# A change to a kernel

A Trainium2 kernel in raw Bass for eight cores. Each change is traced through the code before it is run; then its result is given, and at the end why.

## The inputs

From the reference program:

~~~python
D_MODEL = 2048
BATCH = 1
SEQ = 8192
DEPTH = 2
DEC_BATCH = 16
DEC_SEQ = 16
PAST_LEN = 1024
CHUNK = 64
N_MIXERS = 2
N_ATTN_LAYERS = (DEPTH + 1) // 2
N_CONV_LAYERS = DEPTH // 2
HEAD_DIM = 64
N_HEADS = D_MODEL // HEAD_DIM
N_KV_HEADS = 8
GROUP = N_HEADS // N_KV_HEADS
ATTN_WIDTH = N_HEADS * HEAD_DIM
KV_WIDTH = N_KV_HEADS * HEAD_DIM
WINDOW = 128
WIN_CHUNKS = WINDOW // CHUNK
ROT_DIM = HEAD_DIM // 4
ROPE_THETA = 500000.0
CONV_WIDTH = 31
CONV_CH = D_MODEL
LN_EPS = 1e-5
DEEPNORM_ALPHA = (2.0 * DEPTH) ** 0.25
DEEPNORM_BETA = (8.0 * DEPTH) ** -0.25
def setup_inputs(seed: int = 0) -> dict:
    key = jax.random.key(seed)
    ks = jax.random.split(key, 20)
    f32 = jnp.float32
    wc = min(WINDOW, PAST_LEN)
    nrm = lambda k, shape, s: jax.random.normal(k, shape, f32) * s
    return {
        'x_prompt': nrm(ks[0], (BATCH, SEQ, D_MODEL), 1.0),
        'x_sample': nrm(ks[1], (DEC_BATCH, DEC_SEQ, D_MODEL), 1.0),
        'cache_k': nrm(ks[2], (N_ATTN_LAYERS, DEC_BATCH, wc, N_KV_HEADS, HEAD_DIM), 1.0),
        'cache_v': nrm(ks[3], (N_ATTN_LAYERS, DEC_BATCH, wc, N_KV_HEADS, HEAD_DIM), 1.0),
        'state_conv': nrm(ks[4], (N_CONV_LAYERS, DEC_BATCH, CONV_WIDTH - 1, CONV_CH), 0.5),
        'attn_w_in': nrm(ks[5], (N_ATTN_LAYERS, D_MODEL, 2 * ATTN_WIDTH + 2 * KV_WIDTH), D_MODEL ** -0.5),
        'attn_sink': nrm(ks[6], (N_ATTN_LAYERS, N_HEADS), 0.5),
        'attn_w_out': nrm(ks[7], (N_ATTN_LAYERS, ATTN_WIDTH, D_MODEL), DEEPNORM_BETA * ATTN_WIDTH ** -0.5),
        'conv_w_in': nrm(ks[8], (N_CONV_LAYERS, D_MODEL, 3 * CONV_CH), D_MODEL ** -0.5),
        'conv_w_dw': nrm(ks[9], (N_CONV_LAYERS, CONV_WIDTH, CONV_CH), CONV_WIDTH ** -0.5),
        'conv_b_dw': nrm(ks[10], (N_CONV_LAYERS, CONV_CH), 0.02),
        'conv_ln_g': 1.0 + nrm(ks[11], (N_CONV_LAYERS, CONV_CH), 0.02),
        'conv_ln_b': nrm(ks[12], (N_CONV_LAYERS, CONV_CH), 0.02),
        'conv_w_out': nrm(ks[13], (N_CONV_LAYERS, CONV_CH, D_MODEL), DEEPNORM_BETA * CONV_CH ** -0.5),
        'post_ln_g': 1.0 + nrm(ks[14], (DEPTH, D_MODEL), 0.02),
        'post_ln_b': nrm(ks[15], (DEPTH, D_MODEL), 0.02),
    }
~~~

## The kernel

This version passes the check below. Parts that the changes do not touch are left out, as marked.

~~~python
import numpy as np
import concourse.bass as bass
import concourse.mybir as mybir
from concourse.bass_utils import run_bass_kernel_spmd
from contextlib import ExitStack
F32 = mybir.dt.float32
BF = mybir.dt.bfloat16
AF = mybir.ActivationFunctionType
OP = mybir.AluOpType
NCORES = 8
ALPHA = float((2.0 * 2) ** 0.25)
EPS = 1e-5
NEG = -30000.0
NSLOT = 1280
NU = 288
NC = 280
NE = 7
GATE_BLOCKS = ((128, 512), (640, 512), (1152, 128))
W_ORDER = (4, 5, 6, 0, 7, 1, 8, 2, 9, 3)
RANGES = ((0, 92), (92, 92), (184, 88))
TILES_C = [(i, i * 128 - 128, 128) for i in range(1, 10)]
TILES_E = [(0, 0), (0, 1), (1, 0), (1, 1), None, (2, 0), (2, 1), (3, 0), (3, 1)]
def conv_order(ct):
    if ct < 2:
        return [(p, r) for r in range(3) for p in "abg"]
    c = [("c", 4 * (ct - 2) + b) for b in range(4)]
    if ct == 15:
        d = [("c", 56 + b) for b in range(4)]
        return [("a", 0), ("b", 0), c[0], ("a", 1), ("b", 1), c[1], ("a", 2), c[2], ("b", 2), c[3],
                ("g", 0), d[0], ("g", 1), d[1], ("g", 2), d[2], d[3]]
    return [("a", 0), ("b", 0), c[0], ("g", 0), ("a", 1), c[1], ("b", 1), ("g", 1), c[2], ("a", 2), ("b", 2), c[3],
            ("g", 2)]
def attn_items():
    items = []
    for jj in range(4):
        for j in range(2, 19):
            if j % 2 == 0:
                i1, i2 = j // 2 - 1, j // 2
            else:
                i1, i2 = (j - 1) // 2, (j - 3) // 2
            items.append(("p", i1, i2, j, jj, 64, 64 * j - 128))
        for b in range(2):
            items.append(("s", b, 9, 19 + b, jj, 16, 1024 + 64 + 32 * b))
    return items
# ... lines 45 to 48 left out
    def flush(n):
        batch = pending[:n]
        ev.append(("flush", num["f"], num["e"], batch))
        num["f"] += 1
        for entry in batch:
            num["e"] += 1
            done[entry[:3]] = num["e"]
        del pending[:n]
    def tok(kind, j, i):
        ev.append(("tok", num["c"], num["t"], kind, j, i, num["r"]))
        num["c"] += 1
        num["t"] += 1
        if kind != "v":
            pending.append((kind, j, i, num["r"]))
            num["r"] += 1
            if len(pending) == 3:
                flush(2)
    def ready(k):
        kind, _, _, j, jj, _, _ = items[k]
        return k < len(items) and ("q", jj, j // 2 if kind == "p" else 9) in done
    def score():
        ev.append(("score", num["ns"]))
        num["ns"] += 1
    def attend(n, queries):
        for _ in range(n):
            k = num["nv"]
            if k == len(items) or not ready(k):
                return
            if num["ns"] == k:
                score()
            if num["ns"] == k + 1 < len(items) and ready(k + 1):
                score()
            ev.append(("value", k, queries and k % 2 == 1))
            num["nv"] += 1
# ... lines 83 to 113 left out
def build_nc():
    nc = bass.Bass("TRN2", target_bir_lowering=False)
    pe, act, dve, pool, sp = nc.tensor, nc.scalar, nc.vector, nc.gpsimd, nc.sync
    def din(name, shape):
        return nc.dram_tensor(name, list(shape), F32, kind="ExternalInput").ap()
    def dout(name, shape):
        return nc.dram_tensor(name, list(shape), F32, kind="ExternalOutput").ap()
# ... lines 121 to 139 left out
    plgd = din("plg", [2, 128, 2048])
    plbd = din("plb", [2, 128, 2048])
    identd = din("ident", [128, 128])
    y_p = dout("y_p", [1024, 2048])
    y_s = dout("y_s", [2, 16, 2048])
# ... lines 145 to 150 left out
    x1s = nc.dram_tensor("x1s", [1152, 2048], F32, kind="Internal").ap()
    us = [nc.dram_tensor("us%d" % i, [128, 4, 288], BF, kind="Internal").ap() for i in range(2)]
    cs = [nc.dram_tensor("cs%d" % i, [4, 128, 280], BF, kind="Internal").ap() for i in range(2)]
    top = {"at": 16512}
    def sb(name, shape, dt, at=None):
        size = int(np.prod(shape[1:])) * (4 if dt == F32 else 2)
        size = (size + 31) // 32 * 32
        if at is None:
            at = top["at"]
            top["at"] = at + size
        return nc.alloc_sbuf_tensor_at(name, list(shape), dt, offset=at), at + size
    B1, _ = sb("B1", [128, 16, NSLOT], BF)
    B2, _ = sb("B2", [128, 16, 1152], BF)
    Wc = [sb("W%d" % i, [128, 16, 512], BF)[0] for i in range(3)]
    identb, _ = sb("identb", [128, 128], BF)
    ident32, _ = sb("ident32", [128, 128], F32)
    onesb, _ = sb("onesb", [128, 64], BF)
    pmask, _ = sb("pmask", [128, 4, 128], F32)
    cmask, _ = sb("cmask", [128, 32], BF)
    cosT, _ = sb("cosT", [128, 10, 8], F32)
    sinT, _ = sb("sinT", [128, 10, 8], F32)
    kmA, _ = sb("kmAs", [128, 24], F32)
    kmB, _ = sb("kmBs", [128, 24], F32)
    hv, _ = sb("hvs", [128, 1], F32)
    esk, _ = sb("esk", [128, 16], F32)
    epst, _ = sb("epst", [128, 1], F32)
    bpoly, _ = sb("bpolys", [128, 64], F32)
    clg, _ = sb("clgs", [128, 16], F32)
    clb, _ = sb("clbs", [128, 16], F32)
    base = top["at"]
    oB1, oB2, oW = 16512, 16512 + 40960, 16512 + 40960 + 36864
    TOP = 229368 // 32 * 32
# ... lines 183 to 246 left out
    stT, _ = sb("stT", [128, 16, 64], BF, p)
    hs, p = sb("hs", [128, 16, 32], BF, p)
# ... lines 249 to 285 left out
    Wk = [Wk0[:, i, :] for i in range(5)] + [Wk6[:, i, :] for i in range(3)] + [Wk9[:, i, :] for i in range(8)]
# ... lines 287 to 289 left out
    lnGe, p = sb("lnGe", [128, 2048], F32, oW)
    mr4 = []
    for i in range(3):
        t, p = sb("mr4_%d" % i, [128, NC], F32, p)
        mr4.append(t)
    mr4.append(mr3)
    assert p <= oW + 12288
    lnBe, p = sb("lnBe", [128, 2048], F32, pe0)
    x32e = []
    for i in range(3):
        ut_at = p
        t, p = sb("x32e_%d" % i, [128, 2048], F32, p)
        x32e.append(t)
    ut_sb, _ = sb("ut_sb", [64, 2048], F32, ut_at)
    stte, p = sb("stte", [128, 4, 6], F32, p)
    mve, p = sb("mve", [128, 2], F32, p)
    sde, p = sb("sde", [128, 1], F32, p)
    rstde, p = sb("rstde", [128, 1], F32, p)
    assert p <= TOP - 12288
    def ps(es, name, shape, dt):
        return es.enter_context(nc.psum_tensor(name, list(shape), dt))
    with ExitStack() as es:
        psA = [ps(es, "psA%d" % i, [128, 512], F32) for i in range(2)]
        psQ = ps(es, "psQ", [128, 1024], BF)
        pS = [ps(es, "pS%d" % i, [128, 512], F32) for i in range(3)]
        pOD = [ps(es, "pOD%d" % i, [128, 512], F32) for i in range(2)]
    with ExitStack() as es:
# ... lines 317 to 334 left out
        pE = [ps(es, "pE%d" % i, [128, 512], F32) for i in range(4)]
        pR = [ps(es, "pR%d" % i, [128, 512], F32) for i in range(4)]
    def sem(name):
        return nc.alloc_semaphore(name=name)
    const_ld, lnc_ld, lne_ld, v_ld, st_ld, wp_ld = (
        sem(x) for x in ("const_ld", "lnc_ld", "lne_ld", "vc_ld", "st_ld", "wp_ld"))
# ... lines 341 to 346 left out
    xe_ld = [sem("xe_ld%d" % i) for i in range(3)]
# ... lines 348 to 350 left out
    y_st = [sem("y_st%d" % i) for i in range(3)]
# ... lines 352 to 364 left out
        sem(x) for x in ("den_dve", "rcp_dve", "ln_act", "rcp_act", "og_dve", "att_pool"))
    yc_pe, zc_dve, stc_dve, sdc_act, nc_dve = (sem(x) for x in ("yc_pe", "zc_dve", "stc_dve", "sdc_act", "normc_dve"))
    ye_pe, ze_dve, ste_dve, sde_act, ne_dve = (sem(x) for x in ("ye_pe", "ze_dve", "ste_dve", "sde_act", "norme_dve"))
    x1b_act, x1T_pe, x1T_act = sem("x1b_act"), sem("x1T_pe"), sem("x1T_act")
    stT_pe, stT_dve = sem("stT_pe"), sem("stT_dve")
    a_pe, b_pe, g_pe, sig_act, sg_act, u_dve, fix_pool = (
        sem(x) for x in ("a_pe", "b_pe", "g_pe", "sig_act", "sg_act", "u_dve", "fix_pool"))
    e_pool, conv_pe, c_act, s1_dve, s2_dve = (sem(x) for x in ("e_pool", "conv_pe", "c_act", "s1_dve", "s2_dve"))
    sum_pe, m2_act, var_dve, sdv_act, r_dve, mr_dve = (
        sem(x) for x in ("sum_pe", "m2_act", "var_dve", "sdv_act", "r_dve", "mr_dve"))
    zm_dve, zs_dve, sw_act, h_pool = (sem(x) for x in ("zm_dve", "zs_dve", "sw_act", "h_pool"))
    rp_act, sce_act, ne_pool = sem("rp_act"), sem("sce_act"), sem("norme_pool")
    ut_pe, ut_act = sem("ut_pe"), sem("ut_act")
    EV, EVAC = stage_a()
    ITEMS = attn_items()
    NI = len(ITEMS)
    FLUSH_OF = {p[3]: e[1] for e in EV if e[0] == "flush" for p in e[3] if p[0] != "c"}
    N_FLUSH = sum(e[0] == "flush" for e in EV)
    FREE, AFTER, g = {}, {}, 0
    for e in EV:
        if e[0] == "tok":
            FREE[e[1]] = (vtail_dve, e[5] - 7) if e[3] == "v" and e[5] >= 8 else (proj_act, e[2] + 1)
            g = e[1] + 1
        elif e[0] == "gate":
            FREE[e[1]] = (gt_dve, e[2] + 1)
            g = e[1] + 1
        elif e[0] == "end":
            AFTER[e[1]] = g
    def phases(ap, n):
        return ap[:, 0:4 * n].rearrange("p (s t) -> p s t", s=4)
    def xe_loaded(n):
        return 16 * (n // 3 + 1) + (16 if n % 3 == 1 and n >= 4 else 0)
    def sync_engine():
        for dst, src in ((ident32[:], identd), (cosT[:].rearrange("p a b -> p (a b)"), cosd),
                         (sinT[:].rearrange("p a b -> p (a b)"), sind), (kmA[:], kmAd), (kmB[:], kmBd),
                         (hv[:], hvd), (esk[:], sinkd), (bpoly[:], bpolyd), (clg[:], clgd), (clb[:], clbd)):
            sp.dma_start(out=dst, in_=src).then_inc(const_ld, 16)
        sp.wait_ge(rot_dve, 9)
        sp.dma_start(out=nk_p[0:64, :], in_=t32[0][64:128, :]).then_inc(kv_st, 16)
        sp.wait_ge(rot_dve, 10)
        sp.dma_start(out=nk_p[64:128, :], in_=t32[1][0:64, :]).then_inc(kv_st, 16)
        for b in range(2):
            sp.dma_start(out=nk_s[b, 112:128, :], in_=t32[1][64 + 32 * b:80 + 32 * b, :]).then_inc(kv_st, 16)
        sp.wait_ge(vtail_dve, 1)
        sp.dma_start(out=nv_p[0:64, :], in_=t32[0][64:128, :]).then_inc(kv_st, 16)
        sp.wait_ge(vtail_dve, 2)
        sp.dma_start(out=nv_p[64:128, :], in_=t32[1][0:64, :]).then_inc(kv_st, 16)
# ... lines 412 to 418 left out
        sp.wait_ge(kv_st, 128)
        sp.dma_start(out=lnGc[:], in_=plgd[0]).then_inc(lnc_ld, 16)
        sp.dma_start(out=lnBc[:], in_=plbd[0]).then_inc(lnc_ld, 16)
        def load_xc(n):
            i = TILES_C[n][0]
            sp.dma_start(out=x32c[n % 3][:], in_=xcat[i * 128:(i + 1) * 128, :]).then_inc(xc_ld[n % 3], 16)
        for n in range(3):
            load_xc(n)
        for n in range(9):
            sp.wait_ge(nc_dve, n + 1)
            sp.dma_start(out=x1s[n * 128:(n + 1) * 128, :], in_=x32c[n % 3][:]).then_inc(x1_st[n % 3], 16)
            if n + 3 < 9:
                sp.wait_ge(x1b_act, n + 1)
                sp.wait_ge(x1_st[n % 3], 16 * (n // 3 + 1))
                load_xc(n + 3)
        def results_back(ct):
            for b in range(4):
                sp.wait_ge(c_act, 4 * ct + b + 1)
                if ct >= 2 and b == 0:
                    sp.wait_ge(c_ld[ct % 2], 64 * (ct // 2))
                sp.dma_start(out=cs[ct % 2][b], in_=cst[b][:]).then_inc(c_st[b], 16)
            for b in range(4):
                sp.wait_ge(c_st[b], 16 * (ct + 1))
                sp.dma_start(out=Cn[32 * b:32 * b + 32, ct, :, :],
                             in_=cs[ct % 2][b].rearrange("(s c) t -> c s t", s=4)).then_inc(c_ld[ct % 2], 16)
# ... lines 444 to 451 left out
                             in_=Ust[ct % 2][32 * b:32 * b + 32, :, :]).then_inc(us_st[ct % 2], 16)
            sp.wait_ge(us_st[ct % 2], 64 * (ct // 2 + 1))
            if ct >= 3:
                sp.wait_ge(conv_pe, 4 * (ct - 2))
            sp.dma_start(out=Up[ct % 3][:], in_=us[ct % 2]).then_inc(up_ld[ct % 3], 16)
            if ct >= 1:
                results_back(ct - 1)
        results_back(15)
        sp.wait_ge(g_pe, 48)
        sp.dma_start(out=lnGe[:], in_=plgd[1]).then_inc(lne_ld, 16)
        def load_xe(n):
            if TILES_E[n] is None:
                sp.dma_start(out=x32e[n % 3][0:16, :], in_=x1s[1088:1104, :]).then_inc(xe_ld[n % 3], 16)
                sp.dma_start(out=x32e[n % 3][16:32, :], in_=x1s[1120:1136, :]).then_inc(xe_ld[n % 3], 16)
            else:
                s, half = TILES_E[n]
                r0 = 64 + s + 512 * half
                sp.dma_start(out=x32e[n % 3][:], in_=x1s[r0:r0 + 509:4, :]).then_inc(xe_ld[n % 3], 16)
        def store_y(n):
            if n < 8:
                sp.wait_ge(ne_pool, n + 1)
            else:
                sp.wait_ge(ne_dve, 1)
            if TILES_E[n] is None:
                sp.dma_start(out=y_s[0], in_=x32e[n % 3][0:16, :]).then_inc(y_st[n % 3], 16)
                sp.dma_start(out=y_s[1], in_=x32e[n % 3][16:32, :]).then_inc(y_st[n % 3], 16)
            else:
                s, half = TILES_E[n]
                r0 = s + 512 * half
                sp.dma_start(out=y_p[r0:r0 + 509:4, :], in_=x32e[n % 3][:]).then_inc(y_st[n % 3], 16)
        sp.wait_ge(conv_pe, 64)
        load_xe(0)
        sp.wait_ge(sum_pe, 4)
        load_xe(1)
        sp.dma_start(out=lnBe[:], in_=plbd[1]).then_inc(lne_ld, 16)
        sp.wait_ge(ut_act, 1)
        for s in range(4):
            t0 = 1 if s < 2 else 0
            r0 = 4 * t0 + s - 2
            sp.dma_start(out=nc_p[r0:30:4, :], in_=ut_sb[16 * s + t0:16 * s + 8, :]).then_inc(ut_st, 16)
            for b in range(2):
                sp.dma_start(out=nc_s[b, 14 + s:30:4, :], in_=ut_sb[16 * s + 8 + 4 * b:16 * s + 12 + 4 * b, :]
                             ).then_inc(ut_st, 16)
        sp.wait_ge(ut_st, 192)
        load_xe(2)
        for n in range(9):
            store_y(n)
            if n + 3 < 9:
                sp.wait_ge(y_st[n % 3], xe_loaded(n))
                load_xe(n + 3)
        sp.wait_ge(kv_st, 128)
        sp.wait_ge(cache_st, 96)
        sp.wait_ge(ut_st, 192)
        for i in range(3):
            sp.wait_ge(y_st[i], xe_loaded(6 + i))
    def pe_project(n, out, lhsT, rhs, done_sem):
        for kk in range(16):
            ins = pe.matmul(out, lhsT=lhsT(kk), rhs=rhs(kk), start=(kk == 0), stop=(kk == 15))
        ins.then_inc(done_sem, 1)
    def tensor_engine():
        pe.wait_ge(const_dve, 1)
        def group(c, blk, lhsT, rhs, cols=512):
            first = c in (0, AFTER[0], AFTER[1], AFTER[2], AFTER[3], AFTER[4], AFTER[5], AFTER[6], AFTER[7], AFTER[8])
            if first:
                pe.wait_ge(wa_ld[blk % 3], 16 * (blk // 3 + 1))
            if c >= 2:
                pe.wait_ge(*FREE[c - 2])
            for kk in range(16):
                if first and kk == 8:
                    pe.wait_ge(wb_ld[blk % 3], 16 * (blk // 3 + 1))
                ins = pe.matmul(psA[c % 2][:, 0:cols], lhsT=lhsT(kk), rhs=rhs(kk), start=(kk == 0), stop=(kk == 15))
            ins.then_inc(proj_pe, 1)
# ... lines 524 to 600 left out
        def x1_transposes(n):
            pe.wait_ge(x1b_act, n + 1)
            if n >= 1:
                pe.wait_ge(x1T_act, n)
            for kk in range(16):
                ins = pe.transpose(out=pT[:, kk * 128:(kk + 1) * 128], in_=x1b[:, kk * 128:(kk + 1) * 128],
                                   identity=identb[:])
            ins.then_inc(x1T_pe, 1)
        g = 0
        for n, (i, c0, m) in enumerate(TILES_C):
            for cg in range(4):
                if n == 0:
                    pe.wait_ge(wo_ld[cg], 16)
                if g >= 6:
                    pe.wait_ge(zc_dve, g - 5)
                W = Wo[cg]
# ... lines 617 to 624 left out
        def project(ct, part, r):
            it = 3 * ct + r
            p, made, free, col = pp[part]
            t0, n = RANGES[r]
            if it >= 2:
                pe.wait_ge(free, it - 1)
            for kk in range(16):
                ins = pe.matmul(phases(p[it % 2], n), lhsT=cw[ct % 2][:, kk, col * 128:(col + 1) * 128],
                                rhs=x1T[:, kk, :, t0:t0 + n], start=(kk == 0), stop=(kk == 15))
            ins.then_inc(made, 1)
        def depthwise(k):
            ct, b = k // 4, k % 4
            if b == 0:
                pe.wait_ge(up_ld[ct % 3], 16 * (ct // 3 + 1))
            pe.wait_ge(e_pool, k + 1)
            if k >= 2:
                pe.wait_ge(s1_dve, k - 1)
            for j in range(9):
                ins = pe.matmul(pc[k % 2][:, 0:NC], lhsT=E4[k % NE][:, 4 * (8 - j):4 * (8 - j) + 4, :],
                                rhs=Up[ct % 3][:, b, j:j + NC], start=(j == 0), stop=(j == 8))
            ins.then_inc(conv_pe, 1)
# ... lines 646 to 668 left out
        pe.wait_ge(s2_dve, 65)
        pe.wait_ge(sg_act, 48)
        for s in range(4):
            pe.matmul(pst[s][0][:, 0:NC], lhsT=pmask[:, s, :], rhs=S1[:], start=True, stop=True)
            pe.matmul(pst[s][1][:, 0:NC], lhsT=pmask[:, s, :], rhs=S2[:], start=True, stop=True).then_inc(sum_pe, 1)
        pe.wait_ge(mr_dve, 2)
        for ct in range(16):
            ins = pe.transpose(out=pU[:, ct * 128:(ct + 1) * 128], in_=utail[:, ct, :], identity=ident32[:])
        ins.then_inc(ut_pe, 1)
        pe.wait_ge(mr_dve, 4)
        for n, tile in enumerate(TILES_E):
            m = 32 if tile is None else 128
            for cg in range(4):
                if n >= 1:
                    pe.wait_ge(ze_dve, 4 * (n - 1) + cg + 1)
                for kk in range(16):
                    if n == 0 and cg == 0 and kk in (0, 5, 8, 11, 14):
                        pe.wait_ge(co_ld[(0, 5, 8, 11, 14).index(kk)], 16)
                    if cg == 0 and kk % 4 == 0:
                        pe.wait_ge(h_pool, 4 * n + (kk // 4 + 1 if tile is not None else 4))
                    if tile is None:
                        h = hs[:, kk, :]
                    else:
                        s, half = tile
                        h = G4[:, kk, s, 8 + 128 * half:136 + 128 * half]
                    ins = pe.matmul(pE[cg][0:m, :], lhsT=h, rhs=Wk[kk][:, cg * 512:(cg + 1) * 512],
                                    start=(kk == 0), stop=(kk == 15))
                ins.then_inc(ye_pe, 1)
    def scalar_engine():
        act.wait_ge(const_ld, 160)
        act.activation(out=esk[:], in_=esk[:], func=AF.Exp).then_inc(esk_act, 1)
        act.wait_ge(esk_act, 1)
        act.activation(out=esk[:], in_=esk[:], func=AF.Copy, scale=2.0).then_inc(esk_act, 1)
        divided = 0
        for ev in EV:
            if ev[0] == "x" and ev[1] % 2 == 0:
                p = ev[1]
                act.wait_ge(xT_pe, p + 1)
                act.activation(out=B1[:, :, p * 128:(p + 1) * 128], in_=psT[:].rearrange("p (k n) -> p k n", k=16),
                               func=AF.Copy).then_inc(xT_act, 1)
            elif ev[0] == "tok":
                _, c, t, kind, j, i, r = ev
                act.wait_ge(proj_pe, c + 1)
                if kind == "v":
                    act.activation(out=V[:, i, :], in_=psA[c % 2][:], func=AF.Copy).then_inc(proj_act, 1)
                else:
                    if r >= 2:
                        act.wait_ge(q16_pool, r - 1)
                    if kind == "q":
                        act.wait_ge(kv_st, 128)
                    act.activation(out=t32[r % 2][:], in_=psA[c % 2][:], func=AF.Copy).then_inc(proj_act, 1)
            elif ev[0] == "gate":
                _, c, m, j, g, c0, n = ev
                act.wait_ge(proj_pe, c + 1)
                if m >= 1:
                    act.wait_ge(gt_dve, m)
                act.activation(out=tg[:, 0:n], in_=psA[c % 2][:, 0:n], func=AF.Tanh, scale=0.5).then_inc(gt_act, 1)
            elif ev[0] == "score":
                k = ev[1]
                _, _, _, bcol, jj, nq, _ = ITEMS[k]
                n4 = 4 * nq
                for h in range(2):
# ... lines 731 to 736 left out
                    act.activation(out=P2[k % 2][:, h * n4:(h + 1) * n4], in_=pS[u % 3][:, 256:256 + n4], func=AF.Exp,
                                   bias=kmB[:, bcol:bcol + 1], scale=0.125).then_inc(P_act, 1)
            elif ev[0] == "value" and ev[2]:
                k = ev[1]
                n4 = 4 * ITEMS[k][5]
                act.wait_ge(den_dve, k + 1)
                act.wait_ge(og_dve, k)
                act.activation(out=rD[:, 0:n4], in_=Dsb[:, 0:n4], func=AF.Ln).then_inc(ln_act, 1)
                divided += 1
                act.wait_ge(ln_act, divided)
                act.activation(out=rD[:, 0:n4], in_=rD[:, 0:n4], func=AF.Exp, scale=-1.0).then_inc(rcp_act, 1)
        def x1_cast(n):
            act.wait_ge(nc_dve, n + 1)
            if n >= 1:
                act.wait_ge(x1T_pe, n)
            act.activation(out=x1b[:], in_=x32c[n % 3][:], func=AF.Copy).then_inc(x1b_act, 1)
        def x1_deviation(n):
            act.wait_ge(stc_dve, 4 * n + 2)
            act.activation(out=sdc[:], in_=mvc[:, 1:2], func=AF.Sqrt, bias=epst[:], scale=1.0).then_inc(sdc_act, 1)
        def x1_evac(n):
            pv = pT[:].rearrange("p (k t s) -> p k s t", k=16, s=4)
            act.wait_ge(x1T_pe, n + 1)
            if n == 0:
                act.activation(out=x1T[:, :, :, 0:24], in_=pv[:, :, :, 8:32], func=AF.Copy).then_inc(x1T_act, 1)
            elif n < 8:
                t0 = 24 + 32 * (n - 1)
                act.activation(out=x1T[:, :, :, t0:t0 + 32], in_=pv, func=AF.Copy).then_inc(x1T_act, 1)
            else:
                act.activation(out=x1T[:, :, :, 248:264], in_=pv[:, :, :, 0:16], func=AF.Copy)
                act.activation(out=x1T[:, :, :, 264:268], in_=pv[:, :, :, 16:20], func=AF.Copy)
                act.activation(out=x1T[:, :, :, 268:272], in_=pv[:, :, :, 24:28], func=AF.Copy).then_inc(x1T_act, 1)
        for n in range(8):
            x1_deviation(n)
# ... lines 770 to 772 left out
        def half_tanh(ct, r):
            it = 3 * ct + r
            n = 4 * RANGES[r][1]
            act.wait_ge(b_pe, it + 1)
            if it >= 2:
                act.wait_ge(u_dve, it - 1)
            act.activation(out=sig[it % 2][:, 0:n], in_=pb[it % 2][:, 0:n], func=AF.Tanh, scale=0.5).then_inc(sig_act, 1)
        def gate(ct, r):
            it = 3 * ct + r
            t0, n = RANGES[r]
            act.wait_ge(g_pe, it + 1)
            act.activation(out=G4[:, ct, :, t0:t0 + n], in_=phases(pg[it % 2], n), func=AF.Silu).then_inc(sg_act, 1)
        def depthwise_out(k):
            act.wait_ge(conv_pe, k + 1)
            if k >= 4:
                act.wait_ge(c_st[k % 4], 16 * (k // 4))
            act.activation(out=cst[k % 4][:], in_=pc[k % 2][:, 0:NC], func=AF.Identity, bias=bpoly[:, k:k + 1], scale=1.0)
            if k >= 2:
                act.wait_ge(s2_dve, k)
            act.activation(out=sq[k % 2][:], in_=pc[k % 2][:, 0:NC], func=AF.Square, bias=bpoly[:, k:k + 1],
                           scale=1.0).then_inc(c_act, 1)
        for ct in range(16):
            for part, r in conv_order(ct):
# ... lines 796 to 807 left out
        def squared_mean(s):
            act.wait_ge(sum_pe, s + 1)
            act.activation(out=m2[s][:], in_=pst[s][0][:, 0:NC], func=AF.Square, scale=1.0 / 2048).then_inc(m2_act, 1)
        def swish(n):
            for q in range(4):
                act.wait_ge(zs_dve, 4 * n + (4 if TILES_E[n] is None else q + 1))
                w = 64 if TILES_E[n] is None else 128
                for ct in range(4 * q, 4 * q + 4):
                    ins = act.activation(out=zt[n % 2][:, ct, 0:w], in_=zt[n % 2][:, ct, 0:w], func=AF.Silu,
                                         bias=clb[:, ct:ct + 1], scale=clg[:, ct:ct + 1])
                ins.then_inc(sw_act, 1)
        def deviation(s):
            act.wait_ge(var_dve, s + 1)
            act.activation(out=m2[s][:], in_=r4[s][:], func=AF.Sqrt, bias=epst[:], scale=1.0).then_inc(sdv_act, 1)
        def y_deviation(n):
            m = 32 if TILES_E[n] is None else 128
            act.wait_ge(ste_dve, 4 * n + 2)
            act.activation(out=sde[0:m, :], in_=mve[0:m, 1:2], func=AF.Sqrt, bias=epst[0:m, :],
                           scale=1.0).then_inc(sde_act, 1)
        squared_mean(0)
        for s in range(1, 4):
            squared_mean(s)
            deviation(s - 1)
        deviation(3)
        swish(0)
        act.wait_ge(ut_pe, 1)
        act.activation(out=ut_sb[:], in_=pU[:], func=AF.Copy, scale=0.5).then_inc(ut_act, 1)
        act.wait_ge(ut_act, 1)
        for s in range(4):
            act.wait_ge(mr_dve, s + 1)
            act.activation(out=pR[s][:, 0:256], in_=r4[s][:, 0:256], func=AF.Copy)
            act.activation(out=pR[s][:, 256:512], in_=mr4[s][:, 0:256], func=AF.Copy).then_inc(rp_act, 1)
        swish(1)
        for n in range(9):
            y_deviation(n)
            if n + 2 < 9:
                swish(n + 2)
            if n < 8:
                m = 32 if TILES_E[n] is None else 128
                act.wait_ge(ste_dve, 4 * n + 4)
                act.activation(out=x32e[n % 3][0:m, :], in_=x32e[n % 3][0:m, :], func=AF.Copy,
                               scale=rstde[0:m, 0:1]).then_inc(sce_act, 1)
    def vector_tail(n, m, banks, zb, lnG, lnB, stt, mv, sd, rstd, made, xld, xld_at, ln_ld, z_dve, st_dve,
                    sd_act, norm_dve, used):
        for cg in range(4):
            dve.wait_ge(made, 4 * n + cg + 1)
            if cg == 0:
                dve.wait_ge(xld, xld_at)
                if n >= 1:
                    dve.wait_ge(st_dve, 4 * n)
            cs = slice(cg * 512, (cg + 1) * 512)
            dve.scalar_tensor_tensor(out=zb[0:m, cs], in0=zb[0:m, cs], scalar=ALPHA, in1=banks[cg][0:m, :],
                                     op0=OP.mult, op1=OP.add).then_inc(z_dve, 1)
            dve.wait_ge(z_dve, 4 * n + cg + 1)
            ins = dve.bn_stats(out=stt[0:m, cg, :], in_=zb[0:m, cs])
        ins.then_inc(st_dve, 1)
        dve.wait_ge(st_dve, 4 * n + 1)
        dve.bn_aggr(out=mv[0:m, :], in_=stt[0:m, :, :].rearrange("p a b -> p (a b)")).then_inc(st_dve, 1)
        dve.wait_ge(st_dve, 4 * n + 2)
        if n == 0:
            dve.wait_ge(ln_ld, 32)
        dve.scalar_tensor_tensor(out=zb[0:m, :], in0=zb[0:m, :], scalar=mv[0:m, 0:1], in1=lnG[0:m, :],
                                 op0=OP.subtract, op1=OP.mult).then_inc(st_dve, 1)
        dve.wait_ge(sd_act, n + 1)
        if used is not None and n >= 1:
            dve.wait_ge(used, n)
        dve.reciprocal(out=rstd[0:m, :], in_=sd[0:m, :]).then_inc(st_dve, 1)
        if used is not None and n < 8:
            return
        dve.wait_ge(st_dve, 4 * n + 4)
        dve.scalar_tensor_tensor(out=zb[0:m, :], in0=zb[0:m, :], scalar=rstd[0:m, 0:1], in1=lnB[0:m, :],
                                 op0=OP.mult, op1=OP.add).then_inc(norm_dve, 1)
    def vector_engine():
        dve.wait_ge(const_ld, 160)
        dve.tensor_copy(out=identb[:], in_=ident32[:])
        for s in range(4):
            dve.memset(pmask[:, s, :], 0.0)
            dve.tensor_scalar(out=cmask[32 * s:32 * s + 32, :], in0=ident32[32 * s:32 * s + 32, 32 * s:32 * s + 32],
# ... lines 886 to 894 left out
        for ev in EV:
# ... lines 896 to 900 left out
            elif ev[0] == "tok":
# ... lines 902 to 917 left out
                dve.tensor_tensor(out=rv[2], in0=x2, in1=cb, op=OP.mult)
                dve.tensor_tensor(out=rv[3], in0=x1, in1=sn, op=OP.mult).then_inc(rot1_dve, 1)
                dve.wait_ge(rot1_dve, r + 1)
                dve.tensor_tensor(out=x1, in0=rv[0], in1=rv[1], op=OP.subtract)
                dve.tensor_tensor(out=x2, in0=rv[2], in1=rv[3], op=OP.add).then_inc(rot_dve, 1)
            elif ev[0] == "flush":
                _, f, e, batch = ev
# ... lines 925 to 934 left out
            elif ev[0] == "gate":
# ... lines 936 to 939 left out
                dve.scalar_tensor_tensor(out=SG[j % 2][:, g, c0 - 128:c0 - 128 + n], in0=tg[:, 0:n], scalar=1.0,
                                         in1=psA[c % 2][:, 0:n], op0=OP.add, op1=OP.mult).then_inc(gt_dve, 1)
            elif ev[0] == "value":
                k = ev[1]
# ... lines 944 to 949 left out
                dve.tensor_tensor(out=Dsb[:, 0:n4].rearrange("p (g q) -> p g q", g=4),
                                  in0=pOD[k % 2][:, 256:256 + n4].rearrange("p (g q) -> p g q", g=4), in1=esb,
                                  op=OP.add).then_inc(den_dve, 1)
                if ev[2]:
                    on_act += 1
                    dve.wait_ge(rcp_act, on_act)
                else:
                    on_dve += 1
                    dve.wait_ge(den_dve, k + 1)
                    if k >= 1:
                        dve.wait_ge(og_dve, k)
                    dve.reciprocal(out=rD[:, 0:n4], in_=Dsb[:, 0:n4]).then_inc(rcp_dve, 1)
                    dve.wait_ge(rcp_dve, on_dve)
                if k >= 2:
                    dve.wait_ge(att_pool, k - 1)
                dve.tensor_tensor(out=og[k % 2][:, 0:n4], in0=pOD[k % 2][:, 0:n4], in1=rD[:, 0:n4],
                                  op=OP.mult).then_inc(og_dve, 1)
        for n, (i, c0, m) in enumerate(TILES_C):
            vector_tail(n, m, [pC[(4 * n + cg) % 6] for cg in range(4)], x32c[n % 3], lnGc, lnBc, sttc, mvc, sdc,
                        rstdc, yc_pe, xc_ld[n % 3], 16 * (n // 3 + 1), lnc_ld, zc_dve, stc_dve, sdc_act, nc_dve, None)
        def gated(ct, r):
# ... lines 971 to 973 left out
            U = Ust[ct % 2]
# ... lines 975 to 988 left out
        def sums(k):
            dve.wait_ge(c_act, k + 1)
            if k >= 1:
                dve.wait_ge(s2_dve, k + 1)
            dve.scalar_tensor_tensor(out=S1[:], in0=pc[k % 2][:, 0:NC], scalar=bpoly[:, k:k + 1], in1=S1[:],
                                     op0=OP.add, op1=OP.add).then_inc(s1_dve, 1)
            dve.tensor_tensor(out=S2[:], in0=S2[:], in1=sq[k % 2][:], op=OP.add).then_inc(s2_dve, 1)
        for ct in range(16):
            for part, r in conv_order(ct):
                if part == "b":
                    if ct == 0 and r == 2:
                        dve.wait_ge(stT_pe, 1)
                        dve.tensor_scalar(out=stT[:].rearrange("p c n -> p (c n)"), in0=pT[:, 0:1024], scalar1=2.0,
                                          scalar2=None, op0=OP.mult).then_inc(stT_dve, 1)
                        dve.memset(S1[:], 0.0)
                        dve.memset(S2[:], 0.0).then_inc(s2_dve, 1)
# ... lines 1005 to 1011 left out
        def variance(s):
            dve.wait_ge(m2_act, s + 1)
            dve.scalar_tensor_tensor(out=r4[s][:], in0=pst[s][1][:, 0:NC], scalar=1.0 / 2048, in1=m2[s][:],
                                     op0=OP.mult, op1=OP.subtract).then_inc(var_dve, 1)
        def statistics(s):
            dve.wait_ge(sdv_act, s + 1)
            dve.reciprocal(out=r4[s][:], in_=m2[s][:]).then_inc(r_dve, 1)
            dve.wait_ge(r_dve, s + 1)
            dve.scalar_tensor_tensor(out=mr4[s][:], in0=pst[s][0][:, 0:NC], scalar=1.0 / 2048, in1=r4[s][:],
                                     op0=OP.mult, op1=OP.mult).then_inc(mr_dve, 1)
        def scaled(n):
            z = zt[n % 2]
            if n >= 2:
                dve.wait_ge(h_pool, 4 * (n - 1))
            if TILES_E[n] is None:
                for s in range(4):
                    dve.tensor_tensor(out=z[:, :, 16 * s:16 * s + 16], in0=Cn[:, :, s, 264:280],
                                      in1=r4[s][:, 264:280].unsqueeze(1).broadcast_to([128, 16, 16]),
                                      op=OP.mult).then_inc(zm_dve, 1)
                dve.wait_ge(zm_dve, 4 * (n + 1))
                for s in range(4):
                    dve.tensor_tensor(out=z[:, :, 16 * s:16 * s + 16], in0=z[:, :, 16 * s:16 * s + 16],
                                      in1=mr4[s][:, 264:280].unsqueeze(1).broadcast_to([128, 16, 16]),
                                      op=OP.subtract).then_inc(zs_dve, 1)
                return
            s, half = TILES_E[n]
            fs = slice(128 * half, 128 * half + 128)
            for q in range(4):
                cs = slice(4 * q, 4 * q + 4)
                if n == 0:
                    dve.wait_ge(c_ld[0], 64 * (2 * q + 2))
                    dve.wait_ge(c_ld[1], 64 * (2 * q + 2))
                if n == 0:
                    r, mr = r4[s][:, fs], mr4[s][:, fs]
                else:
                    r, mr = pR[s][:, fs], pR[s][:, 256 + 128 * half:384 + 128 * half]
                    dve.wait_ge(rp_act, s + 1)
                dve.tensor_tensor(out=z[:, cs, :], in0=Cn[:, cs, s, fs], in1=r.unsqueeze(1).broadcast_to([128, 4, 128]),
                                  op=OP.mult).then_inc(zm_dve, 1)
                dve.wait_ge(zm_dve, 4 * n + q + 1)
                dve.tensor_tensor(out=z[:, cs, :], in0=z[:, cs, :], in1=mr.unsqueeze(1).broadcast_to([128, 4, 128]),
                                  op=OP.subtract).then_inc(zs_dve, 1)
        dve.wait_ge(s2_dve, 65)
        variance(0)
        variance(1)
        statistics(0)
        dve.wait_ge(mr_dve, 1)
        scaled(0)
        variance(2)
        variance(3)
        for s in range(1, 4):
            statistics(s)
        dve.wait_ge(mr_dve, 4)
        scaled(1)
        for n, tile in enumerate(TILES_E):
            if n + 2 < 9:
                scaled(n + 2)
            vector_tail(n, 32 if tile is None else 128, pE, x32e[n % 3], lnGe, lnBe, stte,
                        mve, sde, rstde, ye_pe, xe_ld[n % 3], xe_loaded(n), lne_ld, ze_dve, ste_dve, sde_act, ne_dve, sce_act)
    def load_wa(wb, half):
        c0 = W_ORDER[wb] * 512
        pool.dma_start(out=Wc[wb % 3][:, 8 * half:8 * half + 8, :],
                       in_=wina[1024 * half:1024 * half + 1024, c0:c0 + 512].rearrange("(k p) n -> p k n", p=128)
                       ).then_inc((wa_ld, wb_ld)[half][wb % 3], 16)
    def load_cw(ct):
        pool.dma_start(out=cw[ct % 2][:], in_=cwin[:, ct * 384:(ct + 1) * 384].rearrange("(k p) n -> p k n", p=128)
                       ).then_inc(cw_ld[ct % 2], 16)
    def load_cout(k, dst, k0, k1):
        pool.dma_start(out=dst, in_=cwout[k0 * 128:k1 * 128, :].rearrange("(k p) n -> p k n", p=128)
                       ).then_inc(co_ld[k], 16)
    def gpsimd_engine():
        def load_xb(p):
            pool.dma_start(out=xb16[p % 3][:], in_=xcat[p * 128:(p + 1) * 128, :]).then_inc(xb_ld[p % 3], 16)
        def load_wo(cg):
            pool.dma_start(out=Wo[cg][:], in_=waout[:, cg * 512:(cg + 1) * 512].rearrange("(k p) n -> p k n", p=128)
                           ).then_inc(wo_ld[cg], 16)
        load_xb(0)
        load_wa(0, 0)
# ... lines 1090 to 1092 left out
        for ev in EV:
# ... lines 1094 to 1109 left out
            elif ev[0] == "value":
# ... lines 1111 to 1114 left out
                pool.tensor_tensor(out=B2[:, jj * 4:(jj + 1) * 4, qc0:qc0 + nq],
                                   in0=og[k % 2][:, 0:4 * nq].rearrange("p (g q) -> p g q", g=4),
                                   in1=SG[jj % 2][:, :, qc0:qc0 + nq], op=OP.mult).then_inc(att_pool, 1)
            elif ev[0] == "end":
                b = ev[1]
# ... lines 1120 to 1138 left out
        def bands(ct):
            for k in range(4 * ct, 4 * ct + 4):
                if k >= NE:
                    pool.wait_ge(conv_pe, k - NE + 1)
                pool.tensor_tensor(out=E4[k % NE][:], in0=cmask[:].unsqueeze(1).broadcast_to([128, 36, 32]),
                                   in1=wpoly[:, k, :].unsqueeze(2).broadcast_to([128, 36, 32]),
                                   op=OP.mult).then_inc(e_pool, 1)
        pool.wait_ge(const_dve, 2)
        pool.wait_ge(wp_ld, 16)
# ... lines 1148 to 1151 left out
        for ct in range(16):
            U = Ust[ct % 2]
# ... lines 1154 to 1159 left out
            pool.tensor_scalar(out=U[:, :, 0:8], in0=U[:, :, 0:8], scalar1=hv[:, 0:1], scalar2=1.0, op0=OP.mult,
                               op1=OP.mult).then_inc(fix_pool, 1)
            if ct < 15:
                pool.wait_ge(g_pe, 3 * ct + 3)
# ... lines 1164 to 1178 left out
        def gate_out(n):
            z = zt[n % 2]
            for q in range(4):
                if TILES_E[n] is None:
                    pool.wait_ge(sw_act, 4 * n + 4)
                    h = G4[:, :, q, 264:272].rearrange("p c (b t) -> p c b t", b=2)
                    out = hs[:].rearrange("p c (b t s) -> p c b t s", b=2, s=4)[:, :, :, :, q]
                    zq = z[:, :, 16 * q:16 * q + 16].rearrange("p c (b t) -> p c b t", t=4)[:, :, 0:4:3, :]
                else:
                    s, half = TILES_E[n]
                    pool.wait_ge(sw_act, 4 * n + q + 1)
                    out = h = G4[:, 4 * q:4 * q + 4, s, 8 + 128 * half:136 + 128 * half]
                    zq = z[:, 4 * q:4 * q + 4, :]
                pool.tensor_tensor(out=out, in0=zq, in1=h, op=OP.mult).then_inc(h_pool, 1)
        gate_out(0)
        gate_out(1)
        for n in range(8):
            if n + 2 < 9:
                gate_out(n + 2)
            m = 32 if TILES_E[n] is None else 128
            pool.wait_ge(sce_act, n + 1)
            pool.tensor_tensor(out=x32e[n % 3][0:m, :], in0=x32e[n % 3][0:m, :], in1=lnBe[0:m, :],
                               op=OP.add).then_inc(ne_pool, 1)
    sync_engine()
    tensor_engine()
    scalar_engine()
    vector_engine()
    gpsimd_engine()
    return nc
def _perm_q():
    perm = np.zeros(2048, dtype=np.int64)
    for j in range(4):
        for g in range(4):
            for half in range(2):
                for d in range(64):
                    perm[(j * 4 + g) * 128 + half * 64 + d] = ((2 * j + half) * 4 + g) * 64 + d
    return perm
_NC_CACHE = {}
def kernel(x_prompt, x_sample, cache_k, cache_v, state_conv, attn_w_in, attn_sink, attn_w_out,
# ... lines 1218 to 1246 left out
    bpoly = np.ascontiguousarray(np.tile(np.asarray(conv_b_dw, f)[0].reshape(64, 32).T, (4, 1)))
# ... lines 1248 to 1307 left out
    R = res.results
# ... lines 1309 to 1319 left out
~~~

## The check

Each version is built for the chip and then run in the instruction-level simulator with its race detector on. The run must end, and the outputs must be finite and agree with the reference within bounds. A version can fail by a data race, a semaphore race, a deadlock, NaN or inf, wrong values, a read of memory that it has not written, or a refusal by the build. The simulator fills memory that was never written with NaN and refuses most reads of bytes that still belong to an earlier tile. The race detector takes semaphore waits and drains, with what follows from them, as order. Queue order serves between TensorE's matmuls and transposes, except in the row-tile case below; on another engine it does not order a compute instruction's write after an earlier compute instruction's read, whatever the distance. It also counts as data races, when nothing orders them, two engines on one PSUM bank and 32-partition quadrant, reads included; two matmuls from different row tiles of one tiling mode into one bank and quadrant; and two Pool instructions in which different Q7 cores both read or both write the same 16 partitions, the cores being counted from each operand's start partition. A wait on an engine's compute instruction covers its earlier compute instructions. Most reads of SBUF or PSUM bytes last written under another tensor's name are refused, padding included.

## Change 1, to the kernel above

~~~diff
--- before.py
+++ after.py
@@ -165,6 +165,7 @@
     identb, _ = sb("identb", [128, 128], BF)
     ident32, _ = sb("ident32", [128, 128], F32)
     onesb, _ = sb("onesb", [128, 64], BF)
+    oPM = top["at"]
     pmask, _ = sb("pmask", [128, 4, 128], F32)
     cmask, _ = sb("cmask", [128, 32], BF)
     cosT, _ = sb("cosT", [128, 10, 8], F32)
@@ -301,6 +302,13 @@
         t, p = sb("x32e_%d" % i, [128, 2048], F32, p)
         x32e.append(t)
     ut_sb, _ = sb("ut_sb", [64, 2048], F32, ut_at)
+    lnGs, _ = sb("lnGs", [128, 512], F32, oB1 + 32768)
+    lnBs, _ = sb("lnBs", [128, 512], F32, oPM)
+    gmask, ps_ = sb("gmask", [128, 128], F32, oB2 + 35840)
+    mvs, ps_ = sb("mvs", [128, 2], F32, ps_)
+    sds, ps_ = sb("sds", [128, 1], F32, ps_)
+    rstds, ps_ = sb("rstds", [128, 1], F32, ps_)
+    assert ps_ <= oW
     stte, p = sb("stte", [128, 4, 6], F32, p)
     mve, p = sb("mve", [128, 2], F32, p)
     sde, p = sb("sde", [128, 1], F32, p)
@@ -375,6 +383,7 @@
     zm_dve, zs_dve, sw_act, h_pool = (sem(x) for x in ("zm_dve", "zs_dve", "sw_act", "h_pool"))
     rp_act, sce_act, ne_pool = sem("rp_act"), sem("sce_act"), sem("norme_pool")
     ut_pe, ut_act = sem("ut_pe"), sem("ut_act")
+    lns_ld, gm_dve, smp_dve, smp_pe = sem("lns_ld"), sem("gm_dve"), sem("smp_dve"), sem("smp_pe")
     EV, EVAC = stage_a()
     ITEMS = attn_items()
     NI = len(ITEMS)
@@ -393,7 +402,7 @@
     def phases(ap, n):
         return ap[:, 0:4 * n].rearrange("p (s t) -> p s t", s=4)
     def xe_loaded(n):
-        return 16 * (n // 3 + 1) + (16 if n % 3 == 1 and n >= 4 else 0)
+        return 16 * (n // 3 + 1) + (112 if n % 3 == 1 and n >= 4 else 0)
     def sync_engine():
         for dst, src in ((ident32[:], identd), (cosT[:].rearrange("p a b -> p (a b)"), cosd),
                          (sinT[:].rearrange("p a b -> p (a b)"), sind), (kmA[:], kmAd), (kmB[:], kmBd),
@@ -461,8 +470,11 @@
         sp.dma_start(out=lnGe[:], in_=plgd[1]).then_inc(lne_ld, 16)
         def load_xe(n):
             if TILES_E[n] is None:
-                sp.dma_start(out=x32e[n % 3][0:16, :], in_=x1s[1088:1104, :]).then_inc(xe_ld[n % 3], 16)
-                sp.dma_start(out=x32e[n % 3][16:32, :], in_=x1s[1120:1136, :]).then_inc(xe_ld[n % 3], 16)
+                for cg in range(4):
+                    for b in range(2):
+                        sp.dma_start(out=x32e[n % 3][32 * cg + 16 * b:32 * cg + 16 * b + 16, 0:512],
+                                     in_=x1s[1088 + 32 * b:1104 + 32 * b, 512 * cg:512 * cg + 512]
+                                     ).then_inc(xe_ld[n % 3], 16)
             else:
                 s, half = TILES_E[n]
                 r0 = 64 + s + 512 * half
@@ -473,8 +485,11 @@
             else:
                 sp.wait_ge(ne_dve, 1)
             if TILES_E[n] is None:
-                sp.dma_start(out=y_s[0], in_=x32e[n % 3][0:16, :]).then_inc(y_st[n % 3], 16)
-                sp.dma_start(out=y_s[1], in_=x32e[n % 3][16:32, :]).then_inc(y_st[n % 3], 16)
+                for cg in range(4):
+                    for b in range(2):
+                        sp.dma_start(out=y_s[b, :, 512 * cg:512 * cg + 512],
+                                     in_=x32e[n % 3][32 * cg + 16 * b:32 * cg + 16 * b + 16, 0:512]
+                                     ).then_inc(y_st[n % 3], 16)
             else:
                 s, half = TILES_E[n]
                 r0 = s + 512 * half
@@ -483,6 +498,10 @@
         load_xe(0)
         sp.wait_ge(sum_pe, 4)
         load_xe(1)
+        for cg in range(4):
+            for dst, src in ((lnGs, plgd), (lnBs, plbd)):
+                sp.dma_start(out=dst[32 * cg:32 * cg + 32, :], in_=src[1, 0:32, 512 * cg:512 * cg + 512]
+                             ).then_inc(lns_ld, 16)
         sp.dma_start(out=lnBe[:], in_=plbd[1]).then_inc(lne_ld, 16)
         sp.wait_ge(ut_act, 1)
         for s in range(4):
@@ -678,6 +697,15 @@
         pe.wait_ge(mr_dve, 4)
         for n, tile in enumerate(TILES_E):
             m = 32 if tile is None else 128
+            if tile is None:
+                pe.wait_ge(h_pool, 4 * n + 4)
+                pe.wait_ge(ze_dve, 4 * n - 3)
+                for kk in range(16):
+                    for cg in range(4):
+                        ins = pe.matmul(pE[0][32 * cg:32 * cg + 32, :], lhsT=hs[:, kk, :],
+                                        rhs=Wk[kk][:, cg * 512:(cg + 1) * 512], start=(kk == 0), stop=(kk == 15))
+                ins.then_inc(ye_pe, 4)
+                continue
             for cg in range(4):
                 if n >= 1:
                     pe.wait_ge(ze_dve, 4 * (n - 1) + cg + 1)
@@ -694,6 +722,10 @@
                     ins = pe.matmul(pE[cg][0:m, :], lhsT=h, rhs=Wk[kk][:, cg * 512:(cg + 1) * 512],
                                     start=(kk == 0), stop=(kk == 15))
                 ins.then_inc(ye_pe, 1)
+                if n == 5 and cg == 1:
+                    pe.wait_ge(gm_dve, 1)
+                    pe.wait_ge(smp_dve, 2)
+                    pe.matmul(pR[0][:, 0:2], lhsT=gmask[:], rhs=mve[:], start=True, stop=True).then_inc(smp_pe, 1)
     def scalar_engine():
         act.wait_ge(const_ld, 160)
         act.activation(out=esk[:], in_=esk[:], func=AF.Exp).then_inc(esk_act, 1)
@@ -820,10 +852,12 @@
             act.wait_ge(var_dve, s + 1)
             act.activation(out=m2[s][:], in_=r4[s][:], func=AF.Sqrt, bias=epst[:], scale=1.0).then_inc(sdv_act, 1)
         def y_deviation(n):
-            m = 32 if TILES_E[n] is None else 128
-            act.wait_ge(ste_dve, 4 * n + 2)
-            act.activation(out=sde[0:m, :], in_=mve[0:m, 1:2], func=AF.Sqrt, bias=epst[0:m, :],
-                           scale=1.0).then_inc(sde_act, 1)
+            if TILES_E[n] is None:
+                act.wait_ge(smp_dve, 4)
+                act.activation(out=sds[:], in_=mvs[:, 1:2], func=AF.Sqrt, bias=epst[:], scale=-1.0).then_inc(sde_act, 1)
+            else:
+                act.wait_ge(ste_dve, 4 * n + 2)
+                act.activation(out=sde[:], in_=mve[:, 1:2], func=AF.Sqrt, bias=epst[:], scale=1.0).then_inc(sde_act, 1)
         squared_mean(0)
         for s in range(1, 4):
             squared_mean(s)
@@ -838,15 +872,28 @@
             act.activation(out=pR[s][:, 0:256], in_=r4[s][:, 0:256], func=AF.Copy)
             act.activation(out=pR[s][:, 256:512], in_=mr4[s][:, 0:256], func=AF.Copy).then_inc(rp_act, 1)
         swish(1)
+        def finish(n):
+            if TILES_E[n] is None:
+                act.wait_ge(smp_dve, 6)
+                act.activation(out=x32e[n % 3][:, 0:512], in_=x32e[n % 3][:, 0:512], func=AF.Copy,
+                               scale=rstds[:, 0:1]).then_inc(sce_act, 1)
+            else:
+                act.wait_ge(ste_dve, 4 * n + 4)
+                act.activation(out=x32e[n % 3][:], in_=x32e[n % 3][:], func=AF.Copy,
+                               scale=rstde[:, 0:1]).then_inc(sce_act, 1)
         for n in range(9):
+            if n == 4:
+                swish(6)
+                continue
+            if n == 5:
+                y_deviation(4)
             y_deviation(n)
             if n + 2 < 9:
                 swish(n + 2)
+            if n == 5:
+                finish(4)
             if n < 8:
-                m = 32 if TILES_E[n] is None else 128
-                act.wait_ge(ste_dve, 4 * n + 4)
-                act.activation(out=x32e[n % 3][0:m, :], in_=x32e[n % 3][0:m, :], func=AF.Copy,
-                               scale=rstde[0:m, 0:1]).then_inc(sce_act, 1)
+                finish(n)
     def vector_tail(n, m, banks, zb, lnG, lnB, stt, mv, sd, rstd, made, xld, xld_at, ln_ld, z_dve, st_dve,
                     sd_act, norm_dve, used):
         for cg in range(4):
@@ -870,7 +917,7 @@
                                  op0=OP.subtract, op1=OP.mult).then_inc(st_dve, 1)
         dve.wait_ge(sd_act, n + 1)
         if used is not None and n >= 1:
-            dve.wait_ge(used, n)
+            dve.wait_ge(used, 4 if n == 5 else n)
         dve.reciprocal(out=rstd[0:m, :], in_=sd[0:m, :]).then_inc(st_dve, 1)
         if used is not None and n < 8:
             return
@@ -1063,11 +1110,50 @@
             statistics(s)
         dve.wait_ge(mr_dve, 4)
         scaled(1)
+        def sample_sums(n):
+            x = x32e[n % 3]
+            dve.wait_ge(ye_pe, 4 * n + 4)
+            dve.wait_ge(xe_ld[n % 3], xe_loaded(n))
+            dve.wait_ge(ste_dve, 4 * n)
+            dve.wait_ge(sde_act, n)
+            dve.scalar_tensor_tensor(out=x[:, 0:512], in0=x[:, 0:512], scalar=ALPHA, in1=pE[0][:], op0=OP.mult,
+                                     op1=OP.add).then_inc(ze_dve, 4)
+            dve.wait_ge(ze_dve, 4 * n + 4)
+            dve.bn_stats(out=stte[:, 0, :], in_=x[:, 0:512]).then_inc(ste_dve, 4)
+            dve.wait_ge(ste_dve, 4 * n + 4)
+            dve.bn_aggr(out=mve[:], in_=stte[:, 0, :]).then_inc(smp_dve, 1)
+            dve.wait_ge(smp_dve, 1)
+            dve.scalar_tensor_tensor(out=mve[:, 1:2], in0=mve[:, 0:1], scalar=mve[:, 0:1], in1=mve[:, 1:2],
+                                     op0=OP.mult, op1=OP.add).then_inc(smp_dve, 1)
+        def sample_norm(n):
+            x = x32e[n % 3]
+            dve.wait_ge(smp_pe, 1)
+            dve.tensor_copy(out=mvs[:], in_=pR[0][:, 0:2]).then_inc(smp_dve, 1)
+            dve.wait_ge(smp_dve, 3)
+            dve.scalar_tensor_tensor(out=mvs[:, 1:2], in0=mvs[:, 0:1], scalar=mvs[:, 0:1], in1=mvs[:, 1:2],
+                                     op0=OP.mult, op1=OP.subtract).then_inc(smp_dve, 1)
+            dve.wait_ge(lns_ld, 128)
+            dve.scalar_tensor_tensor(out=x[:, 0:512], in0=x[:, 0:512], scalar=mvs[:, 0:1], in1=lnGs[:],
+                                     op0=OP.subtract, op1=OP.mult).then_inc(smp_dve, 1)
+        for s in range(4):
+            ins = dve.tensor_scalar(out=gmask[32 * s:32 * s + 32, :].rearrange("p (a b) -> p a b", a=4),
+                                    in0=ident32[32 * s:32 * s + 32, 32 * s:32 * s + 32].unsqueeze(1).broadcast_to([32, 4, 32]),
+                                    scalar1=0.25, scalar2=None, op0=OP.mult)
+        ins.then_inc(gm_dve, 1)
         for n, tile in enumerate(TILES_E):
+            if tile is None:
+                sample_sums(n)
+                scaled(n + 2)
+                continue
             if n + 2 < 9:
                 scaled(n + 2)
-            vector_tail(n, 32 if tile is None else 128, pE, x32e[n % 3], lnGe, lnBe, stte,
+            if n == 5:
+                sample_norm(4)
+            vector_tail(n, 128, pE, x32e[n % 3], lnGe, lnBe, stte,
                         mve, sde, rstde, ye_pe, xe_ld[n % 3], xe_loaded(n), lne_ld, ze_dve, ste_dve, sde_act, ne_dve, sce_act)
+            if n == 5:
+                dve.wait_ge(sde_act, 5)
+                dve.reciprocal(out=rstds[:], in_=sds[:]).then_inc(smp_dve, 1)
     def load_wa(wb, half):
         c0 = W_ORDER[wb] * 512
         pool.dma_start(out=Wc[wb % 3][:, 8 * half:8 * half + 8, :],
@@ -1195,10 +1281,15 @@
         for n in range(8):
             if n + 2 < 9:
                 gate_out(n + 2)
-            m = 32 if TILES_E[n] is None else 128
+            if n == 4:
+                continue
+            if n == 5:
+                pool.wait_ge(sce_act, 5)
+                pool.wait_ge(lns_ld, 128)
+                pool.tensor_tensor(out=x32e[1][:, 0:512], in0=x32e[1][:, 0:512], in1=lnBs[:],
+                                   op=OP.add).then_inc(ne_pool, 1)
             pool.wait_ge(sce_act, n + 1)
-            pool.tensor_tensor(out=x32e[n % 3][0:m, :], in0=x32e[n % 3][0:m, :], in1=lnBe[0:m, :],
-                               op=OP.add).then_inc(ne_pool, 1)
+            pool.tensor_tensor(out=x32e[n % 3][:], in0=x32e[n % 3][:], in1=lnBe[:], op=OP.add).then_inc(ne_pool, 1)
     sync_engine()
     tensor_engine()
     scalar_engine()
~~~

### Trace

1. Hunks in order.
- `oPM` records the address of `pmask`.
- New SBUF: `lnGs`, `lnBs`, `gmask`, `mvs`, `sds`, `rstds`.
- New semaphores: `lns_ld`, `gm_dve`, `smp_dve`, `smp_pe`.
- `xe_loaded` gains 112 where it had 16.
- SP: tile 4 loads and stores as eight pieces, and eight `lns_ld` DMAs are added.
- PE: tile 4 goes into four quadrants of `pE[0]`; a `gmask` matmul into `pR[0]` sits inside tile 5.
- ACT: `y_deviation(4)` and `finish(4)` move into n=5.
- DVE: the `used` threshold for n=5 is 4; `sample_sums`, `sample_norm` and the `gmask` build are new; a late reciprocal fills `rstds`.
- Pool: tile 4's bias add moves into n=5.

2. Space. `gmask` starts at oB2+35840 and takes 512 bytes, then three 32-byte pads, ending at 36448 of 36864, so `ps_ <= oW` holds. `lnBs` is 512*4 = 2048 bytes, exactly `pmask` (4*128*4). `lnGs` covers oB1+32768 to 34816. The tensors placed over B1 and B2 later are in left-out lines; `stT` and `hs` share one start, with sizes 2048 and 1024. What else lies there cannot be read, so no fault is charged.

3. Is `pmask` still read when `lnBs` lands? Its printed late readers are the four pairs of sum matmuls, the second of each pair incrementing `sum_pe`. SP passes `sp.wait_ge(sum_pe, 4)` before the loop. Four groups of 32 partitions by 512 columns fill both new tensors; 8*16 = 128, the value DVE and Pool wait for. Closed by that `sum_pe` wait.

4. Load counts for slot 1: tile 1 gives 16, tile 4 adds 128 to make 144, tile 7 makes 160. `xe_loaded(4)` = 32+112 = 144 and `xe_loaded(7)` = 48+112 = 160. `y_st[1]` climbs by the same numbers, so the wait before `load_xe(7)` and the final wait agree. Row 32*cg+16*b+i takes x1s row 1088+32*b+i, columns 512*cg on, and goes back to `y_s[b]` at the same columns. The layout is consistent.

5. PE tile 4. `pe.wait_ge(h_pool, 20)` covers `gate_out(4)`. `ze_dve` >= 13 is DVE's read of `pE[0]` in tile 3; reads of banks 1 to 3 may go on, in other banks. Each kk writes partitions 32*cg to 32*cg+31. Could one group's start clear another's bits? The Trainium skill's PSUM page limits the clear to the bank × the quadrants written, so four interleaved groups are independent. All use K=128, so there are no different row tiles. The TensorE page allows output starts 0/32/64/96. `ye_pe` += 4 on the last matmul takes 16 to 20; matmuls complete in program order, so 20 covers all four.

6. `sample_sums(4)` waits `ye_pe` 20, `xe_ld[1]` 144, `ste_dve` 16, `sde_act` 4. The last protects `mve` from ACT's read for tile 3, and 16 protects `mve` and `stte` from DVE's own earlier reads. `ze_dve` goes to 20; `bn_stats` fills stte[:,0,:] and `ste_dve` goes to 20; `bn_aggr` makes `smp_dve` 1, and mean²+var makes it 2. Each dependent read has its wait between. The increments of 4 keep tile 5's thresholds: PE waits 17 to 20, tail waits 20 and then 21 onward. A step of 4 on an engine semaphore differs from the overview's general statement of 1; no printed builder line refuses it.

7. The `gmask` matmul. Block (s,a) is 0.25 times a 32 identity, so each output row averages its four column groups: mean and E[x²]. All 128 rows are written under that name, input and output start in the same quadrant, and `gm_dve` follows the last. The operands are fp32 like the passing `pmask` and `S1`. Is `pR[0]` free? ACT wrote it, and `scaled(1)` (s=0, half 1) is its last DVE reader, since tiles 2 and 3 use s=1, 5 and 6 s=2, and 7 and 8 s=3. DVE took `rp_act` first, and `smp_dve` 2 comes after `scaled(1)` on DVE. Closed by `pe.wait_ge(smp_dve, 2)`.

8. `sample_norm(4)` waits `smp_pe` 1, copies to `mvs` (3), then makes mean²−E[x²] (4), which is minus the variance. ACT uses `scale=-1.0` plus eps: the right sign. Then x minus mean times `lnGs` gives 5; `bn_stats`' read of x was retired by the `ste_dve` 20 wait. Tail 5 overwrites `mve` in `bn_aggr`, after `smp_pe` ordered PE's read.

9. Does the new order close a cycle? PE tile 5 needs `h_pool` 24: Pool n=3 `gate_out(5)`, from ACT n=3 `swish(5)`. DVE n=4 runs sums then `scaled(6)`, needing `h_pool` 20. ACT n=4 does `swish(6)` only. DVE n=5: `scaled(7)` needs 24, present; `sample_norm` needs PE's small matmul, which needs `smp_dve` 2, already given. ACT n=5 meets `smp_dve` 4, `sde_act` 5, then `ste_dve` 22 from tail 5, `sde_act` 6. Tail 5 then needs `sce_act` 4, the finishes of tiles 0 to 3, which also frees `rstde`. After it DVE writes `rstds`, `smp_dve` 6; ACT's `swish(7)` needs `zs_dve` 32 from `scaled(7)`, then `finish(4)` and `finish(5)` make `sce_act` 5 and 6. Would waiting for 5 in tail 5 have mattered? It would have locked, as `finish(4)` follows tail 5; the 4 avoids this.

10. Pool n=4 does `gate_out(6)` and continues. At n=5 `gate_out(7)` needs `sw_act` 32, met by `swish(7)` before `finish(4)`. Then `sce_act` 5, `lns_ld` 128, `ne_pool` 5; then 6. SP's `store_y(4)` waits 5. `load_xe(6)` precedes it, so slot 0 is not held. Tails 6, 7 and 8 wait `sce_act` 6, 7 and 8, all reached.

11. Weighing: no printed race, count mismatch or cycle remains. The riskiest new access is the matmul into `pR[0]` reading `mve`, closed by `pe.wait_ge(smp_dve, 2)` before and `dve.wait_ge(smp_pe, 1)` after. Residual doubt rests on the unseen placements in B1 and B2 and the builder's view of a matmul output at partition 96. The forecast is that the check will be passed.

Verdict before the run: it passes the check (chance of passing: 77 in 100).

### Result

The version passed the check. It also gave the right result on a Trainium2 chip.

## Why change 1 passed

A near version deadlocked:

~~~text
DeadlockException: Deadlock detected!
simulate(): machine quiescent with 5 timeline(s) still parked — deadlock:
  Core 0: ACT waits for DVE, DVE waits for ACT.
  Core 0: ACT is stuck at I-10798 (EventSemaphore, just before kernel.py:878): smp_dve (Sem222) is 5 and must be >= 6. DVE I-12999 (Reciprocal, kernel.py:1156) would add 1, but comes 3 instructions after I-12996, where DVE is stuck.
  Core 0: DVE is stuck at I-12996 (EventSemaphore, just before kernel.py:921): sce_act (Sem216) is 4 and must be >= 5. ACT I-10799 (Activation, kernel.py:878) would add 1, but comes 1 instruction after I-10798, where ACT is stuck; 3 more instructions would add to it.
[cut]
~~~

From that version to this one:

~~~diff
--- before.py
+++ after.py
@@ -918,5 +918,5 @@
         dve.wait_ge(sd_act, n + 1)
         if used is not None and n >= 1:
-            dve.wait_ge(used, n)
+            dve.wait_ge(used, 4 if n == 5 else n)
         dve.reciprocal(out=rstd[0:m, :], in_=sd[0:m, :]).then_inc(st_dve, 1)
         if used is not None and n < 8:
~~~

The riskiest place is the order of ACT and DVE in tile 5. Before this change ACT scaled tile n in its own turn, ahead of `y_deviation(n + 1)`, and that scaling needed only tail n's `ste_dve` counts, so `dve.wait_ge(used, n)` was always reachable. Now ACT skips `finish(4)` in its own turn and runs it after `y_deviation(5)`, and it opens with `act.wait_ge(smp_dve, 6)`. The sixth `smp_dve` count comes from `dve.reciprocal(out=rstds[:], in_=sds[:])`, which DVE issues after tail 5.

So tail 5 may not wait for `finish(4)`. The line `dve.wait_ge(used, 4 if n == 5 else n)` asks only for the finishes of tiles 0 to 3. That is enough: `rstde`, which the tail's reciprocal overwrites, was last read by `finish(3)`, while `finish(4)` reads `rstds`.

The near version kept `dve.wait_ge(used, n)`. Its message shows DVE at `sce_act` 4, needing 5, and ACT at `smp_dve` 5, needing 6. DVE's I-12999 would add that count but stands 3 instructions behind I-12996, the blocked wait; ACT's I-10799 stands behind I-10798. The cycle follows from the code, and the message confirms it.

The trace in hindsight. The forecast was right. Step 9 decided it: it ran tile 5 on each engine, saw that `finish(4)` follows tail 5, and found that a wait for 5 "would have locked"; the near version's message shows exactly that. Step 4's counts recompute: 16, 144, 160. Step 7's claim that `scaled(1)` is the last reader of `pR[0]` also holds.

Step 2's sizes for `stT` and `hs` hold: per partition they are 16*64*2 = 2048 bytes and 16*32*2 = 1024 bytes, and the printed line for `stT` leaves `p` unchanged for `hs`, so the two do share one start. 

The placements left open in step 2 and partition 96 are settled by the pass.

To carry over. When one tile's last step is moved behind the next tile's on one engine, recheck every cumulative wait on that step's semaphore, and ask which buffer the wait protects and who reads it last in the new order.
